# Rework of how the first half of the activations is loaded and its squares summed: dedicated landing buffers, renumbered staging slots, and a later clear of xt

A Trainium2 kernel in raw Bass, reviewed for correctness before it was run.

## The reference

~~~python
import jax, jax.numpy as jnp
from jax import lax
import numpy as np
D_MODEL = 2048
BATCH = 1
SEQ = 1024
DEPTH = 1
D_MIX = D_MODEL
HEAD_DIM = 64
RWKV_WIDTH = D_MIX // 2
RWKV_HEADS = RWKV_WIDTH // HEAD_DIM
DECAY_LORA = 64
ICLR_LORA = 64
ATTN_WIDTH = D_MIX - RWKV_WIDTH
ATTN_Q_HEADS = ATTN_WIDTH // HEAD_DIM
GQA_GROUP = 8
ATTN_KV_HEADS = ATTN_Q_HEADS // GQA_GROUP
KV_WIDTH = ATTN_KV_HEADS * HEAD_DIM
WINDOW = 128
BLOCK = 128
RMS_EPS = 1e-5
LNX_EPS = 64e-5
NEG_INF = -1e30
RWKV_COLS = 4 * RWKV_WIDTH + DECAY_LORA + ICLR_LORA
ATTN_COLS = 2 * ATTN_WIDTH + 2 * KV_WIDTH
IN_COLS = RWKV_COLS + ATTN_COLS
kernel_name = "hymba_rwkv7_swa_sink_alibi_block"
def rmsnorm(x, gain):
    xf = x.astype(jnp.float32)
    y = xf * lax.rsqrt(jnp.mean(xf * xf, axis=-1, keepdims=True) + RMS_EPS)
    return (y * gain.astype(jnp.float32)).astype(x.dtype)
def token_shift_lerp(p, mu):
    prev = jnp.pad(p[:, :-1], ((0, 0), (1, 0), (0, 0)))
    return p + (prev - p) * mu
def rwkv7_scan(r, decay, k, v, kk, a):
    B, T, H, N = r.shape
    b = kk * a
    xs = tuple(jnp.swapaxes(t, 0, 1) for t in (r, decay, k, v, kk, b))
    def step(S, inp):
        r_t, w_t, k_t, v_t, kk_t, b_t = inp
        sa = -jnp.einsum('bhvk,bhk->bhv', S, kk_t)
        S = S * w_t[:, :, None, :] + sa[..., None] * b_t[:, :, None, :] + v_t[..., None] * k_t[:, :, None, :]
        y = jnp.einsum('bhvk,bhk->bhv', S, r_t)
        return S, y
    S0 = jnp.zeros((B, H, N, N), jnp.float32)
    _, ys = lax.scan(step, S0, xs)
    return jnp.swapaxes(ys, 0, 1)
def rwkv7_group(p, mu, w0, w_up, a0, a_up, k_k, k_a, r_k, lnx_gain, lnx_bias):
    B, T, _ = p.shape
    H, N = RWKV_HEADS, HEAD_DIM
    p = token_shift_lerp(p, mu)
    cuts = [RWKV_WIDTH, 2 * RWKV_WIDTH, 3 * RWKV_WIDTH, 3 * RWKV_WIDTH + DECAY_LORA,
            3 * RWKV_WIDTH + DECAY_LORA + ICLR_LORA]
    r, k, v, wd, ad, g = jnp.split(p, cuts, axis=-1)
    w_log = -jax.nn.softplus(-(w0 + jnp.tanh(wd) @ w_up)) - 0.5
    decay = jnp.exp(-jnp.exp(w_log))
    a = jax.nn.sigmoid(a0 + ad @ a_up)
    kk = (k * k_k).reshape(B, T, H, N)
    kk = kk / jnp.maximum(jnp.linalg.norm(kk, axis=-1, keepdims=True), 1e-12)
    k = k * (1.0 + (a - 1.0) * k_a)
    rh, kh, vh = (t.reshape(B, T, H, N) for t in (r, k, v))
    y = rwkv7_scan(rh, decay.reshape(B, T, H, N), kh, vh, kk, a.reshape(B, T, H, N))
    mean = jnp.mean(y, axis=-1, keepdims=True)
    var = jnp.mean(jnp.square(y - mean), axis=-1, keepdims=True)
    y = ((y - mean) * lax.rsqrt(var + LNX_EPS)).reshape(B, T, RWKV_WIDTH) * lnx_gain + lnx_bias
    bonus = jnp.sum(rh * kh * r_k, axis=-1, keepdims=True) * vh
    y = y + bonus.reshape(B, T, RWKV_WIDTH)
    return y * jax.nn.silu(g)
def alibi_slopes(n_heads):
    h = jnp.arange(1, n_heads + 1, dtype=jnp.float32)
    return jnp.exp2(-8.0 * h / n_heads)
def swa_sink_alibi_group(p, sinks):
    B, T, _ = p.shape
    nb = T // BLOCK
    cuts = [ATTN_WIDTH, ATTN_WIDTH + KV_WIDTH, ATTN_WIDTH + 2 * KV_WIDTH]
    q, k, v, g = jnp.split(p, cuts, axis=-1)
    qb = q.reshape(B, nb, BLOCK, ATTN_KV_HEADS, GQA_GROUP, HEAD_DIM)
    def band(t):
        tb = t.reshape(B, nb, BLOCK, ATTN_KV_HEADS, HEAD_DIM)
        prev = jnp.concatenate([jnp.zeros_like(tb[:, :1]), tb[:, :-1]], axis=1)
        return jnp.concatenate([prev, tb], axis=2)
    kw, vw = band(k), band(v)
    s = jnp.einsum('bnqhgd,bnkhd->bnhgqk', qb, kw) * (HEAD_DIM ** -0.5)
    qi = jnp.arange(BLOCK)[:, None]
    kj = jnp.arange(2 * BLOCK)[None, :]
    dist = BLOCK + qi - kj
    blk = jnp.arange(nb)[:, None, None]
    valid = (dist >= 0) & (dist < WINDOW) & ((blk - 1) * BLOCK + kj[None] >= 0)
    slopes = alibi_slopes(ATTN_Q_HEADS).reshape(ATTN_KV_HEADS, GQA_GROUP)
    s = s - slopes[:, :, None, None] * dist.astype(jnp.float32)
    s = jnp.where(valid[None, :, None, None], s, NEG_INF)
    sink = jnp.broadcast_to(sinks.reshape(ATTN_KV_HEADS, GQA_GROUP)[None, None, :, :, None, None],
                            s.shape[:-1] + (1,))
    prob = jax.nn.softmax(jnp.concatenate([s, sink], axis=-1), axis=-1)[..., :-1]
    o = jnp.einsum('bnhgqk,bnkhd->bnqhgd', prob, vw).reshape(B, T, ATTN_WIDTH)
    return o * jax.nn.silu(g)
def setup_inputs(seed: int = 0) -> dict:
    key = jax.random.key(seed)
    ks = jax.random.split(key, 20)
    f32 = jnp.float32
    L = DEPTH
    x = jax.random.normal(ks[0], (BATCH, SEQ, D_MODEL), f32)
    norm_gain = 1.0 + 0.05 * jax.random.normal(ks[1], (L, D_MODEL), f32)
    w_in = jax.random.normal(ks[2], (L, D_MODEL, IN_COLS), f32) * D_MODEL ** -0.5
    mu_rwkv = jax.random.uniform(ks[3], (L, RWKV_COLS), f32)
    w0 = jax.random.uniform(ks[4], (L, RWKV_WIDTH), f32, minval=-4.0, maxval=1.0)
    w_up = jax.random.normal(ks[5], (L, DECAY_LORA, RWKV_WIDTH), f32) * 0.5 * DECAY_LORA ** -0.5
    a0 = 0.5 * jax.random.normal(ks[6], (L, RWKV_WIDTH), f32)
    a_up = jax.random.normal(ks[7], (L, ICLR_LORA, RWKV_WIDTH), f32) * 0.5 * ICLR_LORA ** -0.5
    k_k = 0.85 + 0.05 * jax.random.normal(ks[8], (L, RWKV_WIDTH), f32)
    k_a = 1.0 + 0.05 * jax.random.normal(ks[9], (L, RWKV_WIDTH), f32)
    r_k = -0.04 + 0.02 * jax.random.normal(ks[10], (L, RWKV_HEADS, HEAD_DIM), f32)
    lnx_gain = 1.0 + 0.05 * jax.random.normal(ks[11], (L, RWKV_WIDTH), f32)
    lnx_bias = 0.01 * jax.random.normal(ks[12], (L, RWKV_WIDTH), f32)
    attn_sinks = 0.5 * jax.random.normal(ks[13], (L, ATTN_Q_HEADS), f32)
    w_out = jax.random.normal(ks[14], (L, D_MIX, D_MODEL), f32) * D_MIX ** -0.5
    final_gain = 1.0 + 0.05 * jax.random.normal(ks[15], (D_MODEL,), f32)
    return {"x": x, "norm_gain": norm_gain, "w_in": w_in, "mu_rwkv": mu_rwkv, "w0": w0,
            "w_up": w_up, "a0": a0, "a_up": a_up, "k_k": k_k, "k_a": k_a, "r_k": r_k,
            "lnx_gain": lnx_gain, "lnx_bias": lnx_bias, "attn_sinks": attn_sinks,
            "w_out": w_out, "final_gain": final_gain}
def reference(x, norm_gain, w_in, mu_rwkv, w0, w_up, a0, a_up, k_k, k_a, r_k,
              lnx_gain, lnx_bias, attn_sinks, w_out, final_gain):
    f32 = jnp.float32
    for l in range(DEPTH):
        h = rmsnorm(x, norm_gain[l])
        proj = (h @ w_in[l]).astype(f32)
        p_rwkv, p_attn = proj[..., :RWKV_COLS], proj[..., RWKV_COLS:]
        y_rwkv = rwkv7_group(p_rwkv, mu_rwkv[l].astype(f32), w0[l].astype(f32),
                             w_up[l].astype(f32), a0[l].astype(f32), a_up[l].astype(f32),
                             k_k[l].astype(f32), k_a[l].astype(f32), r_k[l].astype(f32),
                             lnx_gain[l].astype(f32), lnx_bias[l].astype(f32))
        y_attn = swa_sink_alibi_group(p_attn, attn_sinks[l].astype(f32))
        mix = jnp.concatenate([y_rwkv, y_attn], axis=-1).astype(x.dtype)
        x = x + mix @ w_out[l]
    return rmsnorm(x, final_gain)
_drawn_inputs = setup_inputs
def setup_inputs(seed=0):
    import zlib
    import numpy as np
    out = dict(_drawn_inputs(seed))
    spreads = {}
    factors = {'w_up': 4.345,
     'k_k': 32.098,
     'k_a': 3.496,
     'r_k': 4.218,
     'lnx_gain': 3.563,
     'lnx_bias': 26.272,
     'attn_sinks': 6.888}
    for name, (base, spread) in spreads.items():
        noise = np.random.default_rng([zlib.crc32(name.encode()), seed]).standard_normal(out[name].shape)
        drawn = base * np.exp(spread * noise) if base else spread * noise
        out[name] = __import__('jax').numpy.asarray(drawn.astype(out[name].dtype))
    for name, factor in factors.items():
        out[name] = (out[name] * factor).astype(out[name].dtype)
    return out
~~~

## The kernel before

This version passed the check below.

Parts that the change does not touch are left out, as marked.

~~~python
import math
from contextlib import ExitStack
import concourse.bass as bass
import numpy as np
from concourse import mybir
F32 = mybir.dt.float32
F32R = mybir.dt.float32r
U8 = mybir.dt.uint8
ALU = mybir.AluOpType
ACT = mybir.ActivationFunctionType
AX = mybir.AxisListType.X
P = 128
T = 1024
D = 2048
KC = D // P
HD = 64
PAIRS = 8
HEADS = 2 * PAIRS
LORA = 64
RW = PAIRS * P
AW = PAIRS * P
KVW = 2 * HD
RWKV_COLS = 4 * RW + 2 * LORA
TILES = (RWKV_COLS + 2 * AW + 2 * KVW) // P
C = 64
BT = 128
SUB = 32
SETS = 4
OWN = SUB // SETS
HALF = T // 2
SB = BT // 2
KEYS = BT + SB
NB = HALF // BT
NCH = HALF // C
BH = 2 * NB
QK = KC // 4
DECAY = math.exp(-0.5)
RMS_EPS = 1e-5
LNX_EPS = 64e-5
PRE = 3
PER = 6
SPAN = 4 * PER
INTERVALS = 2 * PAIRS
# ... lines 44 to 46 left out
SEQS = OUT1 + KC
QUARTERS = 4 * SEQS
FIRST = (0, H1, OUT0, OUT1)
RAW, SPLIT, STAGE, SECOND = 3, 5, 5, 6
TAIL = 38
PLACES = 2 * 2 * 2 * (HALF // BT)
K_T, V_T, Q_T, GA_T, R_T, G_T = range(6)
PAR = ["mu_r", "mu_k", "mu_v", "mu_g", "w0", "a0", "k_k", "k_a", "r_k", "gain", "bias"]
NPAR = len(PAR)
CONSTS = {}
# ... lines 57 to 61 left out
CONST_COLS = _at
# ... lines 63 to 87 left out
IN_TURN = tuple(s - 2 for s in FIRST[1:])
# ... lines 89 to 103 left out
TURNS = ((0, 0), (1, 1), (0, 1), (1, 0))
def many(ap, n):
    return ap.unsqueeze(1).broadcast_to([ap.shape[0], n, ap.shape[1]])
def program(nc, io, scr):
    with ExitStack() as ctx:
        def sb(name, shape, dt=F32):
            return ctx.enter_context(nc.sbuf_tensor(name, shape, dt))
# ... lines 111 to 113 left out
        def sem(name):
            return ctx.enter_context(nc.semaphore(name))
        cst = sb("cst", [P, CONST_COLS])
        par = sb("par", [P, PAIRS, NPAR])
        par1 = sb("par1", [P, KC + 1])
        fgain = sb("fgain", [P, KC])
        x_hi = sb("x_hi", [P, KC, HALF], F32R)
        x_lo = sb("x_lo", [P, KC, HALF], F32R)
        w_raw = [sb(f"w_raw{i}", [P, QK * P]) for i in range(RAW)]
        w_hi = [sb(f"w_hi{i}", [P, QK * P], F32R) for i in range(SPLIT)]
# ... lines 124 to 151 left out
        vs = sb("vs", [P, NB + 2, HD])
        late = sb("late", [P, 8, HALF])
        am = late[:, 0:4].rearrange("p b (h c x t) -> p b h c x t", h=2, c=2, x=2)
        kbt = late[:, 4:6].rearrange("p k (b c t) -> p (k b) c t", b=2, c=2)
        uv = late[:, 6:8].rearrange("p c (b h d) -> p c b h d", b=NB, h=2)
        kkt, kkt_r = with_rounded("kkt", [P, BH, C])
        sub_l = sb("sub_l", [P, SUB, SUB])
        sub_io = sb("sub_io", [P, 2, SUB * OWN])
        sub_t = sb("sub_t", [P, max((SUB - 1 - i) * (i // SETS + 1) for i in range(SUB))])
        xt = sb("xt", [P, BH, C])
        ym = sb("ym", [P, BH, C])
        zs, zs_r = with_rounded("zs", [P, BH, C])
# ... lines 164 to 173 left out
        prob = score_at.rearrange("p (x t) -> p x t", t=KEYS)
        mt = score[:].rearrange("p f (m k) -> p (f m) k", m=2)
        gt = pt[:, 0].rearrange("p (b c t) -> p b c t", b=NB, c=2)
        sub_x = sub_io[:, 0].rearrange("p (s j) -> p s j", j=OWN)
        sub_xt = sub_io[:, 1].rearrange("p (j s) -> p j s", s=SUB)
        x32 = sub_io[:, 0].rearrange("p (m t) -> p m t", t=SUB)
        stage = [[own_stage[0][:], own_stage[1][:], own_stage[2][:], k, sw]] * 3
        kw_f = kw[:].rearrange("p v t -> p (v t)")
        stage.append([own_stage[0][:], own_stage[1][:], own_stage[2][:], kw_f[:, 0:HALF], kw_f[:, HALF:2 * HALF]])
        second = [late[:, i] for i in range(SECOND)]
        second_sq = [score[:, 0:2].rearrange("p f t -> p (f t)"), score[:, 2:4].rearrange("p f t -> p (f t)")]
        sq_sum = pt[:, 0]
        c_sq = [kb[:].rearrange("p b s t -> p (b s t)")[:, i * HALF:(i + 1) * HALF] for i in range(2)]
        c_acc = v
        x_in = [lora[:], decay[:].rearrange("p c t -> p (c t)")[:, 0:HALF]]
        flat = [z[:].rearrange("p b t -> p (b t)") for z in (xt, ym, zs, wr, kkt)]
        sub_l_f = sub_l[:].rearrange("p s t -> p (s t)")
        flat += [sub_l_f[:, 0:HALF], sub_l_f[:, HALF:], sub_io[:].rearrange("p x f -> p (x f)")]
        score_f = score[:].rearrange("p (x f) t -> p x (f t)", x=2)
        xn = [[work[:, i] for i in range(8)] + [late[:, i] for i in range(8)],
              flat + [q[:], sa[:], gs[:], bs[:], score_f[:, 0], score_f[:, 1],
                      pt[:, 0], pt[:, 1]]]
        psum = ctx.enter_context(nc.psum_tensor("psum", [P, 8, HALF], F32))
        par1_landed, consts_landed, par_landed = sem("par1_landed"), sem("consts_landed"), sem("par_landed")
        sinks_landed, fgain_landed = sem("sinks_landed"), sem("fgain_landed")
        ident_landed = sem("ident_landed")
        w_landed = [sem(f"w_landed{i}") for i in range(RAW)]
        x_landed = [sem(f"x_landed{i}") for i in range(STAGE)]
        second_landed = [sem(f"second_landed{i}") for i in range(SECOND)]
        second_squared = sem("second_squared")
        up_landed = [sem(f"up_landed{i}") for i in range(2)]
        w_high, w_ready, w_used, tile_read = sem("w_high"), sem("w_ready"), sem("w_used"), sem("tile_read")
        x_high, x_ready = sem("x_high"), sem("x_ready")
        sq_added, ms_done = sem("sq_added"), sem("ms_done")
        rooted = sem("rooted")
        lora_ready, lora_done = sem("lora_ready"), sem("lora_done")
        va_raw, va_full, va_read = sem("va_raw"), sem("va_full"), sem("va_read")
        vs_ready = sem("vs_ready")
# ... lines 212 to 244 left out
        apart = sem("apart")
        def const(name):
            return cst[:, slice(*CONSTS[name])]
        def p(n, name):
            at = PAR.index(name)
            return par[:, n, at:at + 1]
        def current(gq):
            return [(j, gq - base(j)) for j in range(INTERVALS + 1) if 0 <= gq - base(j) < TAIL]
        def summed_in(gq):
            if 4 <= gq < 10:
                return range(3 * (gq - 4), min(3 * (gq - 3), KC))
            return range(gq + 2, gq + 3) if 14 <= gq < 14 + KC else ()
        def bank(s):
            return s % 2 + (4 if s < 2 else 0)
        def chunk_group(gq):
            for ph in range(1, 4):
                group, odd = divmod(gq - (4 * FIRST[ph] - 6), 2)
                if 0 <= group < 4 and not odd:
                    return ph, group
            return None
        with nc.Block() as block:
            @block.sync
            def _(sp):
                def load_w(gq):
                    if gq >= RAW:
                        sp.wait_ge(w_ready, gq - RAW + 1)
                    s, part_ = quarter_at(gq)
                    src = io["w_in"][s % H1, part_] if s < OUT0 else io["w_out"][(s - OUT0) % KC, part_]
                    sp.dma_start(w_raw[gq % RAW][:], src).then_inc(w_landed[gq % RAW], 16)
                def load_x(ph, c):
                    x = 16 * ph + c
                    if x >= STAGE:
                        sp.wait_ge(x_ready, x - STAGE + 1)
                    if ph in (1, 2) and x % STAGE >= 3:
                        sp.wait_ge(kk_read, PAIRS * ph)
                    if ph == 3:
                        sp.wait_ge(s_full, 2 * INTERVALS)
                    cols = slice((ph % 2) * HALF, (ph % 2 + 1) * HALF)
                    if ph < 2:
                        src = io["x_t"][c, :, cols]
                    else:
                        if c < PAIRS:
                            sp.wait_ge(mix_stored, 16 * (PAIRS * (ph - 2) + c + 1))
                        else:
                            sp.wait_ge(mixa_stored, 16 * (PAIRS * (ph - 2) + c - PAIRS + 1))
                        src = scr["MIX"][c, :, cols]
                    sp.dma_start(stage[ph][x % STAGE], src).then_inc(x_landed[x % STAGE], 16)
                def load_second(c):
                    if c >= SECOND:
                        sp.wait_ge(second_squared, c - SECOND + 1)
                    sp.dma_start(second[c % SECOND], io["x_t"][c % KC, :, c // KC * HALF:(c // KC + 1) * HALF]
                                 ).then_inc(second_landed[c % SECOND], 16)
                def load_up(j):
                    if j >= 2:
                        sp.wait_ge(lora_done, 2 * (j - 2) + 2)
                    sp.dma_start(lora_up[j % 2][:], io["lora_up"][j % PAIRS]).then_inc(up_landed[j % 2], 16)
                def recurrence(i, at):
                    if at == 2:
                        sp.wait_ge(a_read, 2 * i + 2)
                        blocks = scr["L"].rearrange("(x c m s t) -> x c s m t", x=2, c=2, s=SUB, t=SUB)
                        for x in range(2):
                            for c in range(2):
                                first = us_rows(c).start + SUB * x
                                sp.dma_start(blocks[x, c],
                                             am[first:first + SUB, :, :, c, 1 - c, SUB * x:SUB * (x + 1)].rearrange(
                                                 "s b h t -> s (b h) t")).then_inc(l_out, 16)
                    if at == 3:
# ... lines 312 to 316 left out
                    if at == 12:
# ... lines 318 to 321 left out
                        for q_ in range(SETS):
                            sp.dma_start(rows[q_], sub_xt[q_::SETS]).then_inc(xt_out, 16)
                        sp.wait_ge(x_out, 16 * (i + 1))
                        columns = scr["X"].rearrange("(c m s j) -> c s m j", c=2, s=SUB, j=OWN)
                        for c in range(2):
                            first = us_rows(c).start
                            sp.dma_start(sub_io[first:first + SUB, 0].rearrange("s (m j) -> s m j", j=OWN), columns[c]
                                         ).then_inc(x_back, 16)
                    if at == 13:
                        sp.wait_ge(xt_out, SETS * 16 * (i + 1))
                        sp.wait_ge(u_full, 2 * i)
                        rows = scr["XT"].rearrange("(x m h t s) -> x h t m s", x=2, h=2, t=SUB, s=SUB)
                        for hh in range(2):
                            for x in range(2):
                                first = HD * hh + SUB * x
                                sp.dma_start(xt[first:first + SUB, :, SUB * x:SUB * (x + 1)], rows[x, hh]
                                             ).then_inc(xt_back, 16)
                    h, n = divmod(i, PAIRS)
                    cols = slice(h * HALF, (h + 1) * HALF)
# ... lines 341 to 347 left out
                def residual(u):
# ... lines 349 to 351 left out
                        sp.wait_ge(rkr_ready, INTERVALS)
                        sp.wait_ge(lora_done, 2 * INTERVALS)
                        sp.wait_ge(exps, INTERVALS)
                    h, t = divmod(u, KC)
                    sp.dma_start(x_in[u % 2], io["x_t"][t, :, h * HALF:(h + 1) * HALF]).then_inc(xin_landed[u % 2], 16)
                def store(h, t):
                    sp.wait_ge(scaled, KC * h + t + 1)
                    sp.dma_start(io["out"][t, :, h * HALF:(h + 1) * HALF], xn[h][t]).then_inc(out_stored, 16)
                load_w(0)
                load_x(0, 0)
                sp.dma_start(par1[:], io["par1"]).then_inc(par1_landed, 16)
                load_x(0, 1)
                for c in range(2, 5):
                    load_x(0, c)
                load_w(1)
                for c in range(5, 9):
                    load_x(0, c)
                load_w(2)
                for c in range(9, 13):
                    load_x(0, c)
                load_w(3)
                for c in range(13, 16):
                    load_x(0, c)
                sp.dma_start(cst[:], io["consts"]).then_inc(consts_landed, 16)
                sp.dma_start(par[:], io["par"]).then_inc(par_landed, 16)
                sp.dma_start(sinks[:], io["sinks"]).then_inc(sinks_landed, 16)
                sp.dma_start(fgain[:], io["final_gain"]).then_inc(fgain_landed, 16)
                sp.dma_start(sub_ident[:], io["sub_ident"]).then_inc(ident_landed, 16)
                load_w(4)
                load_w(5)
                load_up(0)
                load_up(1)
                for gq in range(QUARTERS):
                    if gq + 6 < QUARTERS:
                        load_w(gq + 6)
                    for c in summed_in(gq + 2):
                        load_second(c)
                    for j, at in current(gq):
                        if j >= 1:
                            recurrence(j - 1, at)
                        if j + 2 < INTERVALS and at == 3:
                            load_up(j + 2)
                    for ph in range(1, 4):
                        group, odd = divmod(gq - (4 * FIRST[ph] - 7), 2)
                        if 0 <= group < 4 and not odd:
                            for c in range(4 * group, 4 * group + 4):
                                load_x(ph, c)
                    u = gq // 4 - OUT0
                    if u >= 0 and gq % 4 == 0:
                        residual(u)
                    if gq >= 4 * OUT1 + 9 and gq - 4 * OUT1 - 9 < KC:
                        store(0, gq - 4 * OUT1 - 9)
                for t in range(KC):
                    store(1, t)
                sp.wait_ge(out_stored, 16 * 2 * KC)
            @block.gpsimd
            def _(pool):
                count = [0]
                def then(ins):
                    ins.then_inc(pool_steps, 1)
                    count[0] += 1
                    pool.wait_ge(pool_steps, count[0])
                def inverses(i):
                    pool.wait_ge(x_out, 16 * i)
                    pool.wait_ge(xt_out, SETS * 16 * i)
                    if i:
                        pool.wait_ge(lev_full, 2 * i - 1)
                    pool.wait_ge(ident_landed, 16)
                    then(nc.gpsimd.tensor_copy(sub_io[:, 0], sub_ident[:]))
                    pool.wait_ge(l_in, 16 * (i + 1))
                    for s in range(SUB - 1):
                        below, width = SUB - 1 - s, s // SETS + 1
                        left = sub_l[:, s, s + 1:].unsqueeze(2).broadcast_to([P, below, width])
                        right = sub_x[:, s, 0:width].unsqueeze(1).broadcast_to([P, below, width])
                        t = sub_t[:, 0:below * width].rearrange("p (r c) -> p r c", c=width)
                        then(nc.gpsimd.tensor_tensor(t, left, right, ALU.mult))
                        rows = sub_x[:, s + 1:, 0:width]
                        then(nc.gpsimd.tensor_tensor(rows, rows, t, ALU.subtract))
                    pool.sem_inc(inv_done, 1)
                    then(nc.gpsimd.tensor_copy(sub_xt, sub_x.rearrange("p s j -> p j s")))
                    pool.sem_inc(sub_done, 1)
                def clear(i):
                    pool.wait_ge(pt_full, 2 * i + 2)
                    nc.gpsimd.memset(mt[0:HD, :, HD:P], 0.0)
                    then(nc.gpsimd.memset(mt[HD:P, :, 0:HD], 0.0))
                    pool.sem_inc(mt_zero, 1)
                def accumulate(u):
                    pool.wait_ge(c_squared, u + 1)
                    if u % KC == 0:
                        pool.wait_ge(t_full, 3 * INTERVALS)
                        pool.wait_ge(bonus_read, INTERVALS)
                        if u:
                            pool.wait_ge(mean_done, 1)
                        then(nc.gpsimd.tensor_copy(c_acc[:], c_sq[u % 2]))
                    else:
                        then(nc.gpsimd.tensor_tensor(c_acc[:], c_acc[:], c_sq[u % 2], ALU.add))
                    pool.sem_inc(c_summed, 1)
                nc.gpsimd.memset(xt[:], 0.0)
                nc.gpsimd.memset(state[:], 0.0)
                nc.gpsimd.memset(kw[:, :, 0:BT], 0.0)
                nc.gpsimd.memset(vs[:], 0.0)
                then(nc.gpsimd.memset(va[:, 0], 0.0))
                pool.sem_inc(pool_inited, 1)
                for gq in range(QUARTERS):
                    for j, at in current(gq):
                        if j >= 1:
                            if at == 4:
                                inverses(j - 1)
                            if at == 14:
                                clear(j - 1)
                    for u in range(2 * KC - 1):
                        if gq == done(OUT0 + u) + 1:
                            accumulate(u)
            @block.scalar
            def _(act):
                def copy(dst, src, scale=1.0):
                    return nc.scalar.activation(dst, src, ACT.Copy, scale=scale)
                def high(gq):
                    act.wait_ge(w_landed[gq % RAW], 16 * (gq // RAW + 1))
                    if gq >= SPLIT:
                        act.wait_ge(w_used, gq - SPLIT + 1)
                    copy(w_hi[gq % SPLIT][:], w_raw[gq % RAW][:]).then_inc(w_high, 1)
                def slices(ph, group):
                    if ph:
                        act.wait_ge(w_used, 4 * (FIRST[ph] - 2) + 2 * group + 2)
                    for c in range(4 * group, 4 * group + 4):
                        x = 16 * ph + c
                        act.wait_ge(x_landed[x % STAGE], 16 * (x // STAGE + 1))
                        scale = par1[:, c:c + 1] if ph < 2 else 1.0
                        copy(x_hi[:, c], stage[ph][x % STAGE], scale).then_inc(x_high, 1)
                def square_second(c):
                    act.wait_ge(second_landed[c % SECOND], 16 * (c // SECOND + 1))
                    if c >= 2:
                        act.wait_ge(sq_added, c - 1)
                    nc.scalar.activation(second_sq[c % 2], second[c % SECOND], ACT.Square).then_inc(second_squared, 1)
                def prepare(gq):
                    if gq == 10:
                        act.wait_ge(ms_done, 1)
                        nc.scalar.activation(rms[0][:], psum[:, 2], ACT.Sqrt, bias=eps[:, 0:1]).then_inc(rooted, 1)
                    if gq == 32:
                        act.wait_ge(ms_done, 2)
                        nc.scalar.activation(rms[1][:], psum[:, 4], ACT.Sqrt, bias=eps[:, 0:1]).then_inc(rooted, 1)
                    for c in summed_in(gq):
                        square_second(c)
                    if gq in (13, 4 * H1 + 6):
# ... lines 497 to 499 left out
                    if gq in (base(0) + 5, base(PAIRS) + 5):
                        h = gq // (4 * H1)
                        act.wait_ge(va_full, h + 1)
                        copy(va[:, 1 + NB * h:1 + NB * (h + 1)].rearrange("p b d -> p (b d)"), psum[:, 3 if h else 7]
                             ).then_inc(va_read, 1)
                def channels(j, at):
# ... lines 506 to 519 left out
                    if at == 5:
                        act.wait_ge(k_ready, j + 1)
                        if j >= 2:
                            act.wait_ge(u_full, 2 * (j - 1))
                        nc.scalar.activation(s1, k, ACT.Square, scale=p(n, "k_k"))
                        nc.scalar.activation(kkt_r[:], k, ACT.Square, scale=p(n, "k_k")).then_inc(squares, 1)
                    if at == (20 if last_of_half(j) else 22):
                        act.wait_ge(rkr_ready, j + 1)
                        copy(zs_r[:], s1).then_inc(rkr_high, 1)
                    if at == (23 if last_of_half(j) else 17):
                        act.wait_ge(ga_ready, j + 1)
# ... lines 531 to 540 left out
                def turned_p(i, rnd):
                    act.wait_ge(pt_full, 2 * i + rnd + 1)
                    act.wait_ge(o_full, 2 * i + rnd)
                    copy(pt[:, 0, 0:2 * KEYS], psum[:, 6, 0:2 * KEYS])
                    copy(pt[:, 1, 0:2 * KEYS], psum[:, 7, 0:2 * KEYS]).then_inc(pt_read, 1)
                def recurrence(i, at):
                    if at == 3:
                        act.wait_ge(t_full, 3 * i + 1)
                        for m in range(2):
                            act.wait_ge(t_full, 3 * i + m + 1)
                            copy(late[:, 4 + m], psum[:, 6 + m]).then_inc(t_read, 1)
                        act.wait_ge(t_full, 3 * i + 3)
                        for c in range(2):
                            ins = copy(late[vs_rows(c), 6 + c], psum[vs_rows(c), 2])
                        ins.then_inc(t_read, 1)
                    if at == 6:
                        for c in range(2):
                            act.wait_ge(z_full, i + 1)
                            ins = copy(zs[:, NB * c:NB * (c + 1)].rearrange("p b d -> p (b d)"),
                                       psum[:, 2 + c, 0:NB * C], -1.0)
                        ins.then_inc(z_read, 1)
# ... lines 562 to 565 left out
                    if at == 11:
                        act.wait_ge(kkt_full, i + 1)
                        if i < INTERVALS - 1:
                            act.wait_ge(norm_done, i + 2)
                        copy(kkt[:].rearrange("p m d -> p (m d)"), psum[:, 7]).then_inc(kkt_read, 1)
                        exponentials(i, 1)
                    if at == 14:
                        turned_p(i, 1)
                    if at == 19:
                        act.wait_ge(h_full, i + 1)
                        copy(wr[:].rearrange("p m d -> p (m d)"), psum[:, 7]).then_inc(h_read, 1)
                    if at == 25:
                        act.wait_ge(y_centred, i + 1)
                        if i < INTERVALS - 1:
                            act.wait_ge(bonus_done, i + 2)
                        nc.scalar.activation(ysq[:], ym[:], ACT.Square).then_inc(y_squared, 1)
                    if at == 27:
                        act.wait_ge(y_var, i + 1)
                        nc.scalar.activation(stat[:, 1], stat[:, 1], ACT.Sqrt, bias=eps[:, 1:2], scale=1.0 / HD
                                             ).then_inc(y_root, 1)
                def values_by_chunk(i):
                    act.wait_ge(u_full, 2 * i + 1)
                    for c, hh in TURNS:
                        us = us_rows(c)
                        ins = copy(uv[us, c, :, hh], psum[us, 4 + hh, 0:NB * C].rearrange("p (b d) -> p b d", b=NB))
                    ins.then_inc(u_read, 1)
                def chain(i, m):
                    act.wait_ge(state_full, NCH * i + m + 1)
                    dst = states[:, m + 1] if m < NCH - 1 else state[:, i % PAIRS]
                    copy(dst, psum[:, 6, m * HD:(m + 1) * HD], pc[:, i % 2, m:m + 1]).then_inc(state_new, 1)
                def square(u):
                    h, t = divmod(u, KC)
                    act.wait_ge(tile_read, OUT0 + u + 1)
                    if u >= 2:
                        act.wait_ge(c_summed, u - 1)
                    nc.scalar.activation(c_sq[u % 2], xn[h][t], ACT.Square).then_inc(c_squared, 1)
                def root(h):
                    act.wait_ge(mean_done, h + 1)
                    if h == 0:
                        nc.scalar.activation(rms[0][:], psum[:, 2], ACT.Sqrt, bias=eps[:, 0:1]).then_inc(c_rooted, 1)
                    else:
                        nc.scalar.activation(part[:], psum[:, 2, 0:NB], ACT.Sqrt, bias=eps[:, 0:1]).then_inc(c_rooted, 1)
                act.wait_ge(inited, 1)
                copy(part[:, 0:2], eps[:])
                for part_ in range(4):
                    high(part_)
                    if part_ == 0:
                        act.wait_ge(par1_landed, 16)
                    slices(0, part_)
                act.wait_ge(fgain_landed, 16)
                for gq in range(QUARTERS):
                    for j, at in current(gq):
                        if j >= 1 and 21 <= at < 25:
                            chain(j - 1, 2 * (at - 21) + 1)
                    if gq + 4 < QUARTERS:
                        high(gq + 4)
                    for j, at in current(gq):
                        if j >= 1 and 20 <= at < 24:
                            chain(j - 1, 2 * (at - 20))
                        if j >= 1 and at == 18:
                            values_by_chunk(j - 1)
                    cg = chunk_group(gq)
                    if cg:
                        slices(*cg)
                    prepare(gq)
                    for j, at in current(gq):
# ... lines 632 to 643 left out
            def _(dve):
                count = [0]
                def then(ins):
                    ins.then_inc(steps, 1)
                    count[0] += 1
                    dve.wait_ge(steps, count[0])
                def low(gq):
                    dve.wait_ge(w_high, gq + 1)
                    nc.vector.tensor_tensor(w_lo[gq % SPLIT][:], w_raw[gq % RAW][:], w_hi[gq % SPLIT][:].bitcast(F32),
                                            ALU.subtract).then_inc(w_ready, 1)
                def slices(ph, group):
                    for c in range(4 * group, 4 * group + 4):
                        x = 16 * ph + c
                        dve.wait_ge(x_high, x + 1)
                        src, hi = stage[ph][x % STAGE], x_hi[:, c].bitcast(F32)
                        if ph < 2:
                            ins = nc.vector.scalar_tensor_tensor(x_lo[:, c], src, par1[:, c:c + 1], hi,
                                                                 ALU.mult, ALU.subtract)
                        else:
                            ins = nc.vector.tensor_tensor(x_lo[:, c], src, hi, ALU.subtract)
                        ins.then_inc(x_ready, 1)
                def read_tile(s, dst, scale=None):
                    dve.wait_ge(w_used, done(s))
                    if scale is None:
                        then(nc.vector.tensor_tensor(dst, psum[:, bank(s)], rms[s // H1][:], ALU.mult))
# ... lines 669 to 678 left out
                def shift(dst, mu):
                    then(nc.vector.tensor_tensor(dst, raw[:, 0:HALF], raw[:, 1:HALF + 1], ALU.subtract))
                    then(nc.vector.scalar_tensor_tensor(dst, dst, mu, raw[:, 1:HALF + 1], ALU.mult, ALU.add))
                def shifted(s, h, col, dst, mu):
                    evicted(s, h, col)
                    shift(dst, mu)
                def prepare(gq):
# ... lines 686 to 688 left out
                    s = h * H1
                    for c in summed_in(gq):
                        dve.wait_ge(second_squared, c + 1)
                        if c % KC == 0:
                            if c:
                                dve.wait_ge(ms_done, 1)
                            then(nc.vector.tensor_copy(sq_sum, second_sq[0]))
                        else:
                            then(nc.vector.tensor_tensor(sq_sum, sq_sum, second_sq[c % 2], ALU.add))
                        dve.sem_inc(sq_added, 1)
                    if gq == 36:
# ... lines 700 to 704 left out
                    if at == (5 if h else 12):
                        shifted(s, h, 4 * PAIRS, lora[:], par1[:, KC:KC + 1])
                        dve.sem_inc(lora_ready, 1)
                    if at == (8 if h else 13):
                        dve.wait_ge(w_used, done(s + 1))
                        if h == 0:
                            dve.wait_ge(pool_inited, 1)
# ... lines 712 to 961 left out
                def add(u):
                    h, t = divmod(u, KC)
                    dve.wait_ge(w_used, done(OUT0 + u))
                    dve.wait_ge(xin_landed[u % 2], 16 * (u // 2 + 1))
                    if u == KC:
# ... lines 967 to 984 left out
                nc.vector.memset(decay[:, :, 0:1], 1.0)
                nc.vector.memset(raw[:, 0:1], 0.0)
                then(nc.vector.memset(keep[:], 1))
                then(nc.vector.memset(keep[:].rearrange("p (c t) -> p c t", t=C)[:, :, 0:1], 0))
                dve.sem_inc(inited, 1)
                for part_ in range(4):
                    low(part_)
                    if part_ == 0:
                        dve.wait_ge(par1_landed, 16)
                    slices(0, part_)
                dve.wait_ge(consts_landed, 16)
                dve.wait_ge(par_landed, 16)
                dve.wait_ge(sinks_landed, 16)
                nc.vector.tensor_copy(heads_r[:], const("same_head"))
                then(nc.vector.tensor_scalar(neg_sinks[:], sinks[:], -1.0, None, ALU.mult))
                for gq in range(QUARTERS):
                    for j, at in current(gq):
                        if j >= 1 and at == 8:
                            softmax_norm(j - 1, 0)
                        if j >= 1 and at == 16:
                            level(j - 1, 0)
                    if gq + 4 < QUARTERS:
                        low(gq + 4)
                    for j, at in current(gq):
                        if j >= 1 and at == 18:
                            keys_by_chunk(j - 1)
                    cg = chunk_group(gq)
                    if cg:
                        slices(*cg)
                    for j, at in current(gq):
                        if j >= 1 and at == 1:
                            masked(j - 1, 0)
                            masked(j - 1, 1)
# ... lines 1018 to 1022 left out
                    for j, at in current(gq):
                        if j >= 1 and at == 24:
                            centre(j - 1)
                    prepare(gq)
# ... lines 1027 to 1040 left out
            def _(pe):
                def turn(dst, src):
                    return nc.tensor.transpose(dst, src, const("ident"))
                def quarter(gq, between):
                    s, part_ = quarter_at(gq)
                    if part_ == 0 and s >= 4:
                        pe.wait_ge(tile_read, s - 1)
                    pe.wait_ge(w_ready, gq + 1)
                    for kk in range(QK):
                        c = QK * part_ + kk
                        if s in FIRST:
                            pe.wait_ge(x_ready, 16 * FIRST.index(s) + c + 1)
                        if kk == 2:
                            between()
                        cols = slice(kk * P, (kk + 1) * P)
                        for wt, xx in ((w_hi, x_hi), (w_hi, x_lo), (w_lo, x_hi)):
                            mm = nc.tensor.matmul(psum[:, bank(s)], wt[gq % SPLIT][:, cols], xx[:, c],
                                                  start=(c == 0 and wt is w_hi and xx is x_hi),
                                                  stop=(c == KC - 1 and wt is w_lo))
                        if kk == QK - 1:
                            mm.then_inc(w_used, 1)
                def channels(j, at):
                    if at == (1 if j else 2):
# ... lines 1064 to 1073 left out
                        for x in range(2):
                            rows = slice(x * LORA, (x + 1) * LORA)
                            nc.tensor.matmul(psum[:, 2 + x], lora_up[j % 2][rows, :], lora[rows, :],
                                             start=True, stop=True).then_inc(lora_done, 1)
                    if at == 4 and j % PAIRS == 0:
                        h = j // PAIRS
                        pe.wait_ge(va_raw, h + 1)
# ... lines 1081 to 1164 left out
                def values(i, rnd):
# ... lines 1166 to 1168 left out
                    pe.wait_ge(vs_ready, i // 4 + 1)
                    def add(bb, sub, hh, keys, f, first, last):
                        nonlocal mm
                        at = bb * BT + sub * SB
# ... lines 1173 to 1222 left out
                def recurrence(i, at):
# ... lines 1224 to 1256 left out
                    if at == 18:
                        pe.wait_ge(lev_read, 2 * i + 2)
                        from_heads(4, xt, zs).then_inc(u_full, 1)
                        from_heads(6, xt, kkt).then_inc(u_full, 1)
                    if at == 19:
                        pe.wait_ge(u_read, i + 1)
# ... lines 1263 to 1350 left out
SCRATCH = {
# ... lines 1352 to 1387 left out
def kernel(**inputs):
# ... lines 1389 to 1392 left out
    io = {name: nc.dram_tensor(f"in_{name}", arrays[f"in_{name}"].shape, F32, kind="ExternalInput").ap()
          for name in (n[3:] for n in arrays)}
    scr = {name: nc.dram_tensor(f"scratch_{name}", shape, F32).ap() for name, shape in SCRATCH.items()}
    io["out"] = nc.dram_tensor("out", (KC, P, T), F32, kind="ExternalOutput").ap()
# ... lines 1397 to 1400 left out
~~~

## The change

The first half of x is loaded once into sixteen regions that are idle at the start (the eight slices of `late` plus `xt`, `ym`, `zs`, `wr`, `kkt`, `sub_l` and `sub_io`). The high/low split and the sum of squares both read it there, so the second fetch of that half disappears and its squares start two quarters earlier. Each region gets its own landing semaphore, so none of the sixteen loads waits for a staging slot. The staging ring then serves phases 1 to 3 only. The zeroing of `xt` moves to a point after its borrowed contents have been squared.

~~~diff
--- before.py
+++ after.py
@@ -179,17 +179,18 @@
         x32 = sub_io[:, 0].rearrange("p (m t) -> p m t", t=SUB)
         stage = [[own_stage[0][:], own_stage[1][:], own_stage[2][:], k, sw]] * 3
         kw_f = kw[:].rearrange("p v t -> p (v t)")
         stage.append([own_stage[0][:], own_stage[1][:], own_stage[2][:], kw_f[:, 0:HALF], kw_f[:, HALF:2 * HALF]])
-        second = [late[:, i] for i in range(SECOND)]
         second_sq = [score[:, 0:2].rearrange("p f t -> p (f t)"), score[:, 2:4].rearrange("p f t -> p (f t)")]
         sq_sum = pt[:, 0]
         c_sq = [kb[:].rearrange("p b s t -> p (b s t)")[:, i * HALF:(i + 1) * HALF] for i in range(2)]
         c_acc = v
         x_in = [lora[:], decay[:].rearrange("p c t -> p (c t)")[:, 0:HALF]]
         flat = [z[:].rearrange("p b t -> p (b t)") for z in (xt, ym, zs, wr, kkt)]
         sub_l_f = sub_l[:].rearrange("p s t -> p (s t)")
         flat += [sub_l_f[:, 0:HALF], sub_l_f[:, HALF:], sub_io[:].rearrange("p x f -> p (x f)")]
+        second = [late[:, i] for i in range(SECOND)]
+        first = [late[:, i] for i in range(8)] + flat
         score_f = score[:].rearrange("p (x f) t -> p x (f t)", x=2)
         xn = [[work[:, i] for i in range(8)] + [late[:, i] for i in range(8)],
               flat + [q[:], sa[:], gs[:], bs[:], score_f[:, 0], score_f[:, 1],
                       pt[:, 0], pt[:, 1]]]
@@ -198,8 +199,10 @@
         sinks_landed, fgain_landed = sem("sinks_landed"), sem("fgain_landed")
         ident_landed = sem("ident_landed")
         w_landed = [sem(f"w_landed{i}") for i in range(RAW)]
         x_landed = [sem(f"x_landed{i}") for i in range(STAGE)]
+        xt_zero = sem("xt_zero")
+        first_landed = [sem(f"first_landed{i}") for i in range(KC)]
         second_landed = [sem(f"second_landed{i}") for i in range(SECOND)]
         second_squared = sem("second_squared")
         up_landed = [sem(f"up_landed{i}") for i in range(2)]
         w_high, w_ready, w_used, tile_read = sem("w_high"), sem("w_ready"), sem("w_used"), sem("tile_read")
@@ -250,10 +253,10 @@
             return par[:, n, at:at + 1]
         def current(gq):
             return [(j, gq - base(j)) for j in range(INTERVALS + 1) if 0 <= gq - base(j) < TAIL]
         def summed_in(gq):
-            if 4 <= gq < 10:
-                return range(3 * (gq - 4), min(3 * (gq - 3), KC))
+            if 2 <= gq < 8:
+                return range(3 * (gq - 2), min(3 * (gq - 1), KC))
             return range(gq + 2, gq + 3) if 14 <= gq < 14 + KC else ()
         def bank(s):
             return s % 2 + (4 if s < 2 else 0)
         def chunk_group(gq):
@@ -270,12 +273,14 @@
                         sp.wait_ge(w_ready, gq - RAW + 1)
                     s, part_ = quarter_at(gq)
                     src = io["w_in"][s % H1, part_] if s < OUT0 else io["w_out"][(s - OUT0) % KC, part_]
                     sp.dma_start(w_raw[gq % RAW][:], src).then_inc(w_landed[gq % RAW], 16)
+                def load_first(c):
+                    sp.dma_start(first[c], io["x_t"][c, :, 0:HALF]).then_inc(first_landed[c], 16)
                 def load_x(ph, c):
-                    x = 16 * ph + c
+                    x = 16 * (ph - 1) + c
                     if x >= STAGE:
-                        sp.wait_ge(x_ready, x - STAGE + 1)
+                        sp.wait_ge(x_ready, 16 + x - STAGE + 1)
                     if ph in (1, 2) and x % STAGE >= 3:
                         sp.wait_ge(kk_read, PAIRS * ph)
                     if ph == 3:
                         sp.wait_ge(s_full, 2 * INTERVALS)
@@ -289,12 +294,10 @@
                             sp.wait_ge(mixa_stored, 16 * (PAIRS * (ph - 2) + c - PAIRS + 1))
                         src = scr["MIX"][c, :, cols]
                     sp.dma_start(stage[ph][x % STAGE], src).then_inc(x_landed[x % STAGE], 16)
                 def load_second(c):
-                    if c >= SECOND:
-                        sp.wait_ge(second_squared, c - SECOND + 1)
-                    sp.dma_start(second[c % SECOND], io["x_t"][c % KC, :, c // KC * HALF:(c // KC + 1) * HALF]
-                                 ).then_inc(second_landed[c % SECOND], 16)
+                    sp.wait_ge(second_squared, max(KC, KC + c - SECOND + 1))
+                    sp.dma_start(second[c % SECOND], io["x_t"][c, :, HALF:]).then_inc(second_landed[c % SECOND], 16)
                 def load_up(j):
                     if j >= 2:
                         sp.wait_ge(lora_done, 2 * (j - 2) + 2)
                     sp.dma_start(lora_up[j % 2][:], io["lora_up"][j % PAIRS]).then_inc(up_landed[j % 2], 16)
@@ -327,8 +330,9 @@
                             first = us_rows(c).start
                             sp.dma_start(sub_io[first:first + SUB, 0].rearrange("s (m j) -> s m j", j=OWN), columns[c]
                                          ).then_inc(x_back, 16)
                     if at == 13:
+                        sp.wait_ge(xt_zero, 1)
                         sp.wait_ge(xt_out, SETS * 16 * (i + 1))
                         sp.wait_ge(u_full, 2 * i)
                         rows = scr["XT"].rearrange("(x m h t s) -> x h t m s", x=2, h=2, t=SUB, s=SUB)
                         for hh in range(2):
@@ -357,22 +361,22 @@
                 def store(h, t):
                     sp.wait_ge(scaled, KC * h + t + 1)
                     sp.dma_start(io["out"][t, :, h * HALF:(h + 1) * HALF], xn[h][t]).then_inc(out_stored, 16)
                 load_w(0)
-                load_x(0, 0)
+                load_first(0)
                 sp.dma_start(par1[:], io["par1"]).then_inc(par1_landed, 16)
-                load_x(0, 1)
+                load_first(1)
                 for c in range(2, 5):
-                    load_x(0, c)
+                    load_first(c)
                 load_w(1)
                 for c in range(5, 9):
-                    load_x(0, c)
+                    load_first(c)
                 load_w(2)
                 for c in range(9, 13):
-                    load_x(0, c)
+                    load_first(c)
                 load_w(3)
                 for c in range(13, 16):
-                    load_x(0, c)
+                    load_first(c)
                 sp.dma_start(cst[:], io["consts"]).then_inc(consts_landed, 16)
                 sp.dma_start(par[:], io["par"]).then_inc(par_landed, 16)
                 sp.dma_start(sinks[:], io["sinks"]).then_inc(sinks_landed, 16)
                 sp.dma_start(fgain[:], io["final_gain"]).then_inc(fgain_landed, 16)
@@ -383,10 +387,10 @@
                 load_up(1)
                 for gq in range(QUARTERS):
                     if gq + 6 < QUARTERS:
                         load_w(gq + 6)
-                    for c in summed_in(gq + 2):
-                        load_second(c)
+                    if 12 <= gq < 12 + KC:
+                        load_second(gq - 12)
                     for j, at in current(gq):
                         if j >= 1:
                             recurrence(j - 1, at)
                         if j + 2 < INTERVALS and at == 3:
@@ -445,9 +449,8 @@
                         then(nc.gpsimd.tensor_copy(c_acc[:], c_sq[u % 2]))
                     else:
                         then(nc.gpsimd.tensor_tensor(c_acc[:], c_acc[:], c_sq[u % 2], ALU.add))
                     pool.sem_inc(c_summed, 1)
-                nc.gpsimd.memset(xt[:], 0.0)
                 nc.gpsimd.memset(state[:], 0.0)
                 nc.gpsimd.memset(kw[:, :, 0:BT], 0.0)
                 nc.gpsimd.memset(vs[:], 0.0)
                 then(nc.gpsimd.memset(va[:, 0], 0.0))
@@ -456,8 +459,12 @@
                     for j, at in current(gq):
                         if j >= 1:
                             if at == 4:
                                 inverses(j - 1)
+                        if j == 0 and at == 20:
+                            pool.wait_ge(second_squared, KC)
+                            then(nc.gpsimd.memset(xt[:], 0.0))
+                            pool.sem_inc(xt_zero, 1)
                             if at == 14:
                                 clear(j - 1)
                     for u in range(2 * KC - 1):
                         if gq == done(OUT0 + u) + 1:
@@ -470,21 +477,25 @@
                     act.wait_ge(w_landed[gq % RAW], 16 * (gq // RAW + 1))
                     if gq >= SPLIT:
                         act.wait_ge(w_used, gq - SPLIT + 1)
                     copy(w_hi[gq % SPLIT][:], w_raw[gq % RAW][:]).then_inc(w_high, 1)
+                def first_slices(group):
+                    for c in range(4 * group, 4 * group + 4):
+                        act.wait_ge(first_landed[c], 16)
+                        copy(x_hi[:, c], first[c], par1[:, c:c + 1]).then_inc(x_high, 1)
                 def slices(ph, group):
-                    if ph:
-                        act.wait_ge(w_used, 4 * (FIRST[ph] - 2) + 2 * group + 2)
+                    act.wait_ge(w_used, 4 * (FIRST[ph] - 2) + 2 * group + 2)
                     for c in range(4 * group, 4 * group + 4):
-                        x = 16 * ph + c
+                        x = 16 * (ph - 1) + c
                         act.wait_ge(x_landed[x % STAGE], 16 * (x // STAGE + 1))
                         scale = par1[:, c:c + 1] if ph < 2 else 1.0
                         copy(x_hi[:, c], stage[ph][x % STAGE], scale).then_inc(x_high, 1)
                 def square_second(c):
-                    act.wait_ge(second_landed[c % SECOND], 16 * (c // SECOND + 1))
+                    if c >= KC:
+                        act.wait_ge(second_landed[(c - KC) % SECOND], 16 * ((c - KC) // SECOND + 1))
                     if c >= 2:
                         act.wait_ge(sq_added, c - 1)
-                    nc.scalar.activation(second_sq[c % 2], second[c % SECOND], ACT.Square).then_inc(second_squared, 1)
+                    nc.scalar.activation(second_sq[c % 2], first[c] if c < KC else second[(c - KC) % SECOND], ACT.Square).then_inc(second_squared, 1)
                 def prepare(gq):
                     if gq == 10:
                         act.wait_ge(ms_done, 1)
                         nc.scalar.activation(rms[0][:], psum[:, 2], ACT.Sqrt, bias=eps[:, 0:1]).then_inc(rooted, 1)
@@ -610,9 +621,9 @@
                 for part_ in range(4):
                     high(part_)
                     if part_ == 0:
                         act.wait_ge(par1_landed, 16)
-                    slices(0, part_)
+                    first_slices(part_)
                 act.wait_ge(fgain_landed, 16)
                 for gq in range(QUARTERS):
                     for j, at in current(gq):
                         if j >= 1 and 21 <= at < 25:
@@ -650,12 +661,18 @@
                 def low(gq):
                     dve.wait_ge(w_high, gq + 1)
                     nc.vector.tensor_tensor(w_lo[gq % SPLIT][:], w_raw[gq % RAW][:], w_hi[gq % SPLIT][:].bitcast(F32),
                                             ALU.subtract).then_inc(w_ready, 1)
+                def first_slices(group):
+                    for c in range(4 * group, 4 * group + 4):
+                        dve.wait_ge(x_high, c + 1)
+                        nc.vector.scalar_tensor_tensor(x_lo[:, c], first[c], par1[:, c:c + 1],
+                                                       x_hi[:, c].bitcast(F32), ALU.mult, ALU.subtract
+                                                       ).then_inc(x_ready, 1)
                 def slices(ph, group):
                     for c in range(4 * group, 4 * group + 4):
-                        x = 16 * ph + c
-                        dve.wait_ge(x_high, x + 1)
+                        x = 16 * (ph - 1) + c
+                        dve.wait_ge(x_high, 16 * ph + c + 1)
                         src, hi = stage[ph][x % STAGE], x_hi[:, c].bitcast(F32)
                         if ph < 2:
                             ins = nc.vector.scalar_tensor_tensor(x_lo[:, c], src, par1[:, c:c + 1], hi,
                                                                  ALU.mult, ALU.subtract)
@@ -990,9 +1007,9 @@
                 for part_ in range(4):
                     low(part_)
                     if part_ == 0:
                         dve.wait_ge(par1_landed, 16)
-                    slices(0, part_)
+                    first_slices(part_)
                 dve.wait_ge(consts_landed, 16)
                 dve.wait_ge(par_landed, 16)
                 dve.wait_ge(sinks_landed, 16)
                 nc.vector.tensor_copy(heads_r[:], const("same_head"))
~~~

## The check

The check is the build for the chip, then a run in the instruction-level simulator with its race detector on. The run must end, and the outputs must be finite and agree with the reference within bounds. The ways it can end:

A. it passes
B. a data race: two accesses to the same memory (SBUF, PSUM or DRAM) that nothing orders, a PSUM bank conflict among them
C. a semaphore race: a wait that different increments can meet, or an increment or clear that is not ordered with a wait and can change what the wait sees
D. deadlock or hang: instructions wait on each other for ever, whether the build finds the cycle, the simulator stops, or the run times out
E. NaN or inf turns up in an output or on the way
F. wrong values: finite, but they differ from the reference by more than the check allows
G. a read of memory that was never written or still holds another tile's data, or an access out of bounds
H. the build refuses the kernel: no space, an operand or instruction that the hardware rules do not allow, or a check of the builder such as low-precision accumulation
I. the chip stops the program with an error

## The review, before the run

**Pool loop: place of least trust.** The new block went in between the two arms of `if j >= 1:`. The text now reads `if j == 0 and at == 20:`, wait, memset, `pool.sem_inc(xt_zero, 1)`, and then, at the same indent as those three, `if at == 14: clear(j - 1)`.

The call to `clear` therefore belongs to the `j == 0 and at == 20` branch. Inside that branch `at` is 20, so `at == 14` is never true. Python accepts the indentation, so the build raises no error from it.

Before the change, `clear(i)` ran once for each of the 16 intervals. It zeroed the off-diagonal blocks of `mt` and did `pool.sem_inc(mt_zero, 1)`. After the change it runs zero times, and no other visible code raises `mt_zero`.

The waiter on `mt_zero` is in the omitted lines, but it must exist. `mt` is a view of `score`, Pool wrote it, another engine uses it, and the earlier version passed the race detector. For interval 0 that wait needs a count of 1 and the semaphore stays at 0.

The waiting engine stops around `base(1) + 14` or shortly after, and the others pile up behind it. If nothing waited, stale `prob` data in those blocks would give wrong numbers instead.

**Landing buffers.** `first` has 8 + 8 = 16 entries, each of 512 columns: `xt` is 8×64, `sub_l` is 1024 in two halves, `sub_io` is 2×256. Each has one DMA and one semaphore, and ACT waits `first_landed[c]` for 16. DVE reads after `x_high >= c + 1`. Safe.

**Reuse of the landing buffers.**
- SP's `load_second` waits `second_squared >= max(16, 16 + c - 5)`. For c=5 this is 16 and for c=6 it is 17, which is right for six slots.
- The square of slice 15 waited for `sq_added >= 14`, which DVE raises behind `then`, its wait for a compute instruction that follows its `x_lo` reads, so those reads are covered too.
- DVE itself waits `second_squared` for every slice before it can overwrite `wr`, `ym` or `late`.
- ACT rewrites `kkt_r` in its own order and after `k_ready`.
- Pool waits `second_squared >= KC` before it clears `xt`. It reaches `inverses(0)`, which overwrites `sub_io`, only after that, given intervals about 24 quarters apart.
- The DMA into `sub_l` is issued by SP, which has already passed the same count.

**`xt_zero`.** One increment, and SP waits for 1 before the DMAs into `xt` at `at == 13`. Pool needs only the 16 squares, finished around quarter 7, so this wait can be met.

**Staging ring.**
- `x = 16 * (ph - 1) + c` is used by SP, ACT and DVE alike.
- SP's reuse wait is `16 + x - STAGE + 1`. At x=16 that is 28, the `x_ready` count after phase 1 slice 11, which held the same slot.
- DVE waits `x_high >= 16 * ph + c + 1`, and PE's `x_ready` counts are unchanged.
- Slots 3 and 4 still wait for `kk_read`.

**Squares.** `summed_in` gives 0..15 over quarters 2 to 7 and 16..31 over 14 to 29. ACT and DVE use the same ranges. `second_landed` counts start again from index c − 16 on both sides. ACT's `high(gq + 4)` precedes `prepare(gq)`, and DVE's `low` needs only that, so no cycle arises there.

**Names.** `first` is also a local in SP's `recurrence` and a parameter in PE's `add`. Both are local to their functions and do not disturb the closures.

**Space and numerics.** No new SBUF is allocated and 17 semaphores are added; the visible count leaves room under 256, the core's count, of which some are reserved. The arithmetic of the split is the same expression as before.

The only open suspicion is the lost call to `clear`, and no line closes it. No race was found that would be reported earlier.

A 2%, B 3%, C 0.5%, D 91%, E 0.5%, F 1.5%, G 0.5%, H 1%, I 0%.

Forecast: D

## The result

The version deadlocked.

~~~text
DeadlockException: Deadlock detected!
simulate(): machine quiescent with 58 timeline(s) still parked — deadlock:
  core 0 I-13955: parked on DeviceAcquire { device: Engine { engine: PE, component: WAIT_STAGE }, role: OTHER, parts: DeviceParts { mask: 65535, mode: 0 } }
  core 0 I-13955: parked on SemWait { wait: SyncWait { sync_type: semaphore, id: 208, ant_name: Some("mt_ready"), wait_mode: sem_ge_imm, wait_value: Some(1), wait_reg: None }, receive_overhead_ns: 29 }
  core 0 I-13956: parked on DeviceAcquire { device: Engine { engine: PE, component: WAIT_STAGE }, role: OTHER, parts: DeviceParts { mask: 65535, mode: 0 } }
  core 0 I-13957: parked on DeviceAcquire { device: Engine { engine: PE, component: WAIT_STAGE }, role: OTHER, parts: DeviceParts { mask: 65535, mode: 0 } }
  core 0 I-13958: parked on DeviceAcquire { device: Engine { engine: PE, component: WAIT_STAGE }, role: OTHER, parts: DeviceParts { mask: 65535, mode: 0 } }
  core 0 I-13959: parked on DeviceAcquire { device: Engine { engine: PE, component: WAIT_STAGE }, role: OTHER, parts: DeviceParts { mask: 65535, mode: 0 } }
  core 0 I-13960: parked on DeviceAcquire { device: Engine { engine: PE, component: WAIT_STAGE }, role: OTHER, parts: DeviceParts { mask: 65535, mode: 0 } }
  core 0 I-13961: parked on DeviceAcquire { device: Engine { engine: PE, component: WAIT_STAGE }, role: OTHER, parts: DeviceParts { mask: 65535, mode: 0 } }
  core 0 I-13963: parked on DeviceAcquire { device: Engine { engine: PE, component: WAIT_STAGE }, role: OTHER, parts: DeviceParts { mask: 65535, mode: 0 } }
  core 0 I-13972: parked on DeviceAcquire { device: Engine { engine: PE, component: ISSUE_QUEUE }, role: OTHER, parts: DeviceParts { mask: 65535, mode: 0 } }
  core 0 I-2109: parked on SemWait { wait: SyncWait { sync_type: semaphore, id: 185, ant_name: Some("l_in"), wait_mode: sem_ge_imm, wait_value: Some(32), wait_reg: None }, 
~~~

## The repair

A later version passed the same check. Against the failing version:

~~~diff
--- before.py
+++ after.py
@@ -454,24 +454,24 @@
                 nc.gpsimd.memset(kw[:, :, 0:BT], 0.0)
                 nc.gpsimd.memset(vs[:], 0.0)
                 then(nc.gpsimd.memset(va[:, 0], 0.0))
                 pool.sem_inc(pool_inited, 1)
                 for gq in range(QUARTERS):
                     for j, at in current(gq):
                         if j >= 1:
                             if at == 4:
                                 inverses(j - 1)
+                            if at == 14:
+                                clear(j - 1)
                         if j == 0 and at == 20:
                             pool.wait_ge(second_squared, KC)
                             then(nc.gpsimd.memset(xt[:], 0.0))
                             pool.sem_inc(xt_zero, 1)
-                            if at == 14:
-                                clear(j - 1)
                     for u in range(2 * KC - 1):
                         if gq == done(OUT0 + u) + 1:
                             accumulate(u)
             @block.scalar
             def _(act):
                 def copy(dst, src, scale=1.0):
                     return nc.scalar.activation(dst, src, ACT.Copy, scale=scale)
                 def high(gq):
                     act.wait_ge(w_landed[gq % RAW], 16 * (gq // RAW + 1))
~~~

## Which parts matter

Each of these was run through the same check:

- only the part of the repair at lines 463 to 463 (from `if j == 0 and at == 20:`) of the failing version: passed the check
- only the part of the repair at lines 467 to 468 (from `if at == 14:`) of the failing version: deadlocked, as before

## Why

**The fault.** In Pool's loop over `current(gq)`, the new block was put between the two arms that stood under `if j >= 1:`. The code then reads:

`if j == 0 and at == 20:`
`pool.wait_ge(second_squared, KC)`
`then(nc.gpsimd.memset(xt[:], 0.0))`
`pool.sem_inc(xt_zero, 1)`
`if at == 14:`
`clear(j - 1)`

The last two lines kept their text and their depth, but the `if` that encloses them is now `if j == 0 and at == 20:`. Inside it `at` is 20, so `at == 14` is false on every trip. `clear` was called once for each interval before the change, 16 times in all. After the change it is never called.

**What goes missing.** `clear(i)` zeroes the off-diagonal blocks of `mt` and then does `pool.sem_inc(mt_zero, 1)`. Both are Python calls that emit instructions while the kernel is built. The built program therefore holds none of `clear`'s `mt_zero` increments and none of these memsets, and no other printed line raises `mt_zero`.

**How the message comes about.** PE is parked on `mt_ready` with `wait_value: Some(1)`. That is the lowest count above zero. The instructions behind it, such as I-13956 and I-13957, are parked on acquiring PE's wait stage.

The lines that raise `mt_ready` and the lines that wait for `mt_zero` are among those left out. The natural reading is that the engine that fills `mt` waits for `mt_zero` before it raises `mt_ready`.

The other readable wait, I-2109 on `l_in` for 32, matches `pool.wait_ge(l_in, 16 * (i + 1))` with i = 1, which is in `inverses(1)`. In Pool's code order `clear(0)` should come before `inverses(1)`, if the intervals are spaced as `SPAN` suggests. On that reading Pool's stream has nothing at the place of `clear(0)`, and Pool stopped later, at `inverses(1)`, for data of the next interval.

So the missing `mt_zero` increment is not held up behind another wait. In the printed code it does not exist in any instruction stream. The wait on `l_in` is then most likely a consequence of the stalled engines.

**Which lines of the repair count.** The run of the first part alone decides it. Inserting `if at == 14:` and `clear(j - 1)` before `if j == 0 and at == 20:`, back under `if j >= 1:`, passed. Deleting the two stranded lines alone deadlocked as before. The deletion removes dead code and has no effect on the built program.

The insertion cures the fault and does not silence the check. It brings back the memsets of `mt` as well as the increments, so the data and the signal both return. The rest of the change was left as it was: the landing buffers in `first`, the renumbered staging ring, the `xt_zero` handshake and the new `summed_in`. It passes with the insertion.

**What is not settled.** The message is cut off, so the engine parked on `mt_zero`, if it is listed, cannot be seen. The link from `mt_zero` to `mt_ready` is inferred from the names, the waiting value and the run of the repair.

## On a chip

A chip should hang as well: `clear`'s increment is in no engine's instruction stream, so, if `mt_ready` depends on `mt_zero` as inferred, the wait on PE cannot be met. The Trainium skill, "Debugging Trainium Hangs", gives an unsatisfiable set of semaphore waits as a cause of hangs; no chip run is shown.

## The review in hindsight

The review was right in letter and cause. The deciding step was reading the inserted block by its indentation: "The call to `clear` therefore belongs to the `j == 0 and at == 20` branch", followed by the count of zero calls against sixteen. The review then argued from the earlier version's pass that a waiter on `mt_zero` must exist in the lines left out.

The readable part of the message shows PE on `mt_ready`, by the inferred link further down the chain than the semaphore the review named. The review had said that the first waiter would stop and the others would pile up behind it, which fits.

One safe-list line was weaker than it sounded. "the visible count leaves room under 256" could not be closed from the printed code, because some semaphore declarations are left out. The repaired version's pass shows that the semaphores fit.

## What to carry to other kernels

When a block is inserted into a nested Python `if` that emits instructions, check which `if` now encloses each line after it. Unchanged lines, absent from the diff as additions, can move into another branch without an error from Python. For every semaphore raised inside the touched loop, count the calls that emit the increment over all trips and compare them with the waits. A parked wait for a semaphore's first count can come from an increment that was never emitted, either its own or, as appears to be the case here, one further up the chain, so look for a missing instruction and not only for a cycle.
